# A change to a kernel

A Trainium2 kernel in raw Bass. Each change is traced through the code before it is run; then its result is given, and at the end why.

## The inputs

From the reference program:

~~~python
D_MODEL = 1024
BATCH = 1
SEQ = 512
DEPTH = 1
GRID_W = 64
HEAD_DIM = 64
ATTN_HEADS = 8
ATTN_KV_HEADS = 2
ATTN_GROUP = ATTN_HEADS // ATTN_KV_HEADS
ROPE_THETA = 10000.0
Q_BLOCK = 128
HGRN_HEADS = 8
HGRN_KEY_DIM = 64
HGRN_VAL_DIM = 64
HGRN_CHUNK = 32
ATTN_WIDTH = ATTN_HEADS * HEAD_DIM
KV_WIDTH = ATTN_KV_HEADS * HEAD_DIM
HGRN_KW = HGRN_HEADS * HGRN_KEY_DIM
HGRN_VW = HGRN_HEADS * HGRN_VAL_DIM
D_FF = 2816
NORM_EPS = 1e-6
IN_SPLITS = (ATTN_WIDTH, KV_WIDTH, KV_WIDTH, HGRN_KW, HGRN_KW, HGRN_KW, HGRN_VW, HGRN_VW, D_MODEL, D_MODEL)
IN_WIDTH = 3 * KV_WIDTH + ATTN_WIDTH - KV_WIDTH + 3 * HGRN_KW + 2 * HGRN_VW + 2 * D_MODEL
kernel_name = "hybrid_gqa_axial_hgrn2_macaron"
_drawn_inputs = setup_inputs
def setup_inputs(seed: int = 0) -> dict:
    key = jax.random.key(seed)
    ks = jax.random.split(key, 20)
    f32 = jnp.float32
    def w(k, shape, fan_in):
        return jax.random.normal(k, shape, f32) * (fan_in ** -0.5)
    def gain(k, shape):
        return 1.0 + 0.02 * jax.random.normal(k, shape, f32)
    return {
        "x": jax.random.normal(ks[0], (BATCH, SEQ, D_MODEL), f32),
        "ffn1_norm_g": gain(ks[1], (DEPTH, D_MODEL)),
        "ffn1_w_gate": w(ks[2], (DEPTH, D_MODEL, D_FF), D_MODEL),
        "ffn1_w_up": w(ks[3], (DEPTH, D_MODEL, D_FF), D_MODEL),
        "ffn1_w_down": w(ks[4], (DEPTH, D_FF, D_MODEL), D_FF),
        "mix_norm_g": gain(ks[5], (DEPTH, D_MODEL)),
        "w_in": w(ks[6], (DEPTH, D_MODEL, IN_WIDTH), D_MODEL),
        "q_norm_g": gain(ks[7], (DEPTH, HEAD_DIM)),
        "k_norm_g": gain(ks[8], (DEPTH, HEAD_DIM)),
        "hgrn_lb_logits": 0.1 * jax.random.normal(ks[9], (2, DEPTH + 1, HGRN_KW), f32),
        "hgrn_out_norm_g": gain(ks[10], (DEPTH, HGRN_VW)),
        "w_branch_attn": w(ks[11], (DEPTH, ATTN_WIDTH, D_MODEL), ATTN_WIDTH),
        "w_branch_hgrn": w(ks[12], (DEPTH, HGRN_VW, D_MODEL), HGRN_VW),
        "w_out": w(ks[13], (DEPTH, D_MODEL, D_MODEL), D_MODEL),
        "ffn2_norm_g": gain(ks[14], (DEPTH, D_MODEL)),
        "ffn2_w_gate": w(ks[15], (DEPTH, D_MODEL, D_FF), D_MODEL),
        "ffn2_w_up": w(ks[16], (DEPTH, D_MODEL, D_FF), D_MODEL),
        "ffn2_w_down": w(ks[17], (DEPTH, D_FF, D_MODEL), D_FF),
        "final_norm_g": gain(ks[18], (D_MODEL,)),
    }
def setup_inputs(seed=0):
    import zlib
    import numpy as np
    out = dict(_drawn_inputs(seed))
    spreads = {}
    factors = {'ffn1_norm_g': 5.869,
     'mix_norm_g': 5.759,
     'q_norm_g': 8.0,
     'k_norm_g': 8.0,
     'hgrn_lb_logits': 8.0,
     'hgrn_out_norm_g': 8.0,
     'ffn2_norm_g': 7.548,
     'final_norm_g': 2.91}
    for name, (base, spread) in spreads.items():
        noise = np.random.default_rng([zlib.crc32(name.encode()), seed]).standard_normal(out[name].shape)
        drawn = base * np.exp(spread * noise) if base else spread * noise
        out[name] = __import__('jax').numpy.asarray(drawn.astype(out[name].dtype))
    for name, factor in factors.items():
        out[name] = (out[name] * factor).astype(out[name].dtype)
    return out
~~~

## The kernel

This version passes the check below. Parts that the changes do not touch are left out, as marked.

~~~python
from contextlib import ExitStack
import numpy as np
import concourse.bass as bass
from concourse import mybir
F32 = mybir.dt.float32
F32R = mybir.dt.float32r
I32 = mybir.dt.int32
U32 = mybir.dt.uint32
ALU = mybir.AluOpType
ACT = mybir.ActivationFunctionType
AX = mybir.AxisListType
P = 128
D, S, FF = 1024, 512, 2816
HD = 64
NH, NKV = 8, 2
HH = 8
CHUNK = 32
SUPER = 2 * CHUNK
NSUP = S // SUPER
EPS = 1e-6
ROOT_D = D ** -0.5
KT = D // P
FT = FF // P
ST = S // P
# ... lines 25 to 27 left out
PAIRS = HH // 2
# ... lines 29 to 40 left out
V_TILES = {i: w for w, i in enumerate(i for i, (kind, _) in enumerate(PROJ) if kind in ("av", "hi"))}
# ... lines 42 to 46 left out
TILES = 2 * PAIRS
SCRATCH = 2048
ITEMS = 4 * ST
MIX_CONSTS = [("cos", S), ("sin", S), ("keep", S), ("mask", 2 * SUPER), ("head_mean", P)]
MIX_COLS = sum(w for _, w in MIX_CONSTS)
def build(nc, xT_in, up1, down1, proj, gates, branch, wout, up2, down2, mix_const, small_const, gains, gain_row, lb_logits, x_spill, out):
    with ExitStack() as ctx:
        def sb(name, shape, dt=F32):
            return ctx.enter_context(nc.sbuf_tensor(name, shape, dt))
        def sem(name):
            return ctx.enter_context(nc.semaphore(name))
        small = sb("small", [P, 2 * P])
        ones, ident = small[:, 0:P], small[:, P:2 * P]
# ... lines 60 to 66 left out
        tok_sum = sb("tok_sum", [P, ST, 2])
        tok_b, tok_v, tok_y, tok_t = (sb(n, [P, ST]) for n in ("tok_b", "tok_v", "tok_y", "tok_t"))
# ... lines 69 to 84 left out
        def at(name, kib, shape, dt=F32):
            n = 4 * int(np.prod(shape[1:]))
            assert kib * 1024 + n <= REGION, name
            return nc.alloc_sbuf_tensor_at(name, shape, dt, offset=region_at + int(kib * 1024))
        assert ffn_words * 4 <= 88 * 1024
        g_hi, g_lo = at("g_hi", 0, [P, FT, S], F32R), at("g_lo", 44, [P, FT, S], F32R)
        rs_t = at("rs_t", 94, [P, S])
        gn, sg, un = at("gn", 88, [P, S]), at("sg", 90, [P, S]), at("un", 92, [P, S])
        x_tok = at("x_tok", 94, [P, ST, D])
        out_gain = xT[:, 0:2, :].rearrange("p a b -> p (a b)")
        forget = at("forget", 0, [P, HH, S])
        yb = at("yb", 0, [P, 2 * PAIRS, S], F32R)
        ya_hi, ya_lo = at("ya_hi", 16, [P, 4, S], F32R), at("ya_lo", 24, [P, 4, S], F32R)
        hq, hgate = at("hq", 32, [P, 4, S]), at("hgate", 40, [P, 4, S])
        v_h = at("v_h", 48, [P, ST, S])
        consts = at("consts", 56, [P, MIX_COLS])
        c = {}
        col = 0
        for name, width in MIX_CONSTS:
            c[name] = consts[:, col:col + width]
            col += width
        qk = at("qk", 64, [P, 5, S])
        v_a = at("v_a", 74, [P, ST, P])
        prob = at("prob", 76, [P, 2, S])
        prob_t0 = nc.alloc_sbuf_tensor_at("prob_t0", [P, ST, 4, P], F32, offset=big_at + 2 * 4 * S)
        prob_t1 = [nc.alloc_sbuf_tensor_at("prob_t1a", [P, ST // 2, 4, P], F32, offset=big_at + 6 * 4 * S),
                   at("prob_t1b", 56, [P, ST // 2, 4, P])]
        q_cos = prob
        q_swap = [at("q_swap0", 16, [P, S]), at("q_swap1", 18, [P, S])]
        v_tmp = at("v_tmp", 85, [P, S])
        q_sq, q_ms, q_rs, q_t = (at(n, 87 + 2 * i, [P, S]) for i, n in enumerate(("q_sq", "q_ms", "q_rs", "q_t")))
        silu_tmp = [q_sq, q_ms, q_rs, q_t]
        k_in = [at("k_in0", 64, [P, S]), sq_sum]
        b_cum = [at("b_cum0", 66, [P, S]), at("b_cum1", 68, [P, S])]
        q_pad = [at("q_pad0", 78, [P, 7, S])[:, 0:7:6, :], xT[:, 6:8, :]]
        k_sc = [at("k_sc0", 70, [P, S]), at("k_sc1", 72, [P, S])]
# ... lines 121 to 127 stand in the diff
        decay = [at("decay0", 104, [P, S])[:], at("decay1", 106, [P, S])[:]]
        spare = at("spare", 108, [P, 1, S])
        o_ms, o_rs = at("o_ms", 92, [P, S]), at("o_rs", 94, [P, S])
        o_t = at("o_t", 56, [P, S])
        o_u = at("o_u", 58, [P, S])
        m_hi, m_lo = at("m_hi", 66, [P, KT, S], F32R), at("m_lo", 48, [P, KT, S], F32R)
        places = {"x": xT, "hq": hq, "hgate": hgate, "spare": spare, "k_in0": k_in[0][:].unsqueeze(1),
                  "k_in1": k_in[1][:].unsqueeze(1)}
        gate_at = [places[name][:, n, :] for name, n in GATE_PLACES]
        ps = ctx.enter_context(nc.psum_tensor("ps", [P, 8, S], F32))
        OUT_BANKS = (5, 7)
        UP_BANKS, RES_BANKS, MEAN_BANK, Y_BANKS = (0, 2), 4, 6, (6, 7)
        XT_BANKS, TOK_BANKS = (4, 5, 7), (4, 0)
        raw_loaded = [sem(f"raw_loaded{i}") for i in range(RAW_SLOTS)]
        x_loaded = [sem(f"x_loaded{n}") for n in range(KT)]
        const_loaded, small_loaded, mix_loaded = sem("const_loaded"), sem("small_loaded"), sem("mix_loaded")
        hi_done, lo_done, unit_done = sem("hi_done"), sem("lo_done"), sem("unit_done")
        x_done, sq_done, sum_done = sem("x_done"), sem("sq_done"), sem("sum_done")
        hh_done, h_done, mean_done = sem("hh_done"), sem("h_done"), sem("mean_done")
        rv_done, rln_done, ry_done, rs_done = sem("rv_done"), sem("rln_done"), sem("ry_done"), sem("rs_done")
        gate_read, up_read, sig_done = sem("gate_read"), sem("up_read"), sem("sig_done")
        prod_done, act_done, ghi_done, glo_done = sem("prod_done"), sem("act_done"), sem("ghi_done"), sem("glo_done")
        dve_seq, act_seq, pool_seq = sem("dve_seq"), sem("act_seq"), sem("pool_seq")
        lb_loaded, lb_exp, lb_ready = sem("lb_loaded"), sem("lb_exp"), sem("lb_ready")
        proj_read = sem("proj_read")
        vt_done, vn_done = sem("vt_done"), sem("vn_done")
        qsq_done, qms_done, qeps_done, qr_done = sem("qsq_done"), sem("qms_done"), sem("qeps_done"), sem("qr_done")
        cos_done = sem("cos_done")
        qn_done, rope_done = sem("qn_done"), sem("rope_done")
        qswap_done = [sem(f"qswap_done{i}") for i in range(2)]
        s_done, nm_done, p_done, pt_done = sem("s_done"), sem("nm_done"), sem("p_done"), sem("pt_done")
        pta_done, ptb_done, pv_done = sem("pta_done"), sem("ptb_done"), sem("pv_done")
        inv_done, pn_done, yahi_done, yalo_done = sem("inv_done"), sem("pn_done"), sem("yahi_done"), sem("yalo_done")
        fs_done, sl_done, sil_done = sem("fs_done"), sem("sl_done"), sem("sil_done")
        k_done, lf_done, b_done = sem("k_done"), sem("lf_done"), sem("b_done")
        d1_done, edge_done = sem("d1_done"), sem("edge_done")
        fd_done, fac_done, kfar_done, qfar_done = sem("fd_done"), sem("fac_done"), sem("kfar_done"), sem("qfar_done")
        e5_done = sem("e5_done")
# ... lines 166 to 172 stand in the diff
        oeps_done, or_done, on_done, ybhi_done, yblo_done = (sem(n) for n in (
            "oeps_done", "or_done", "on_done", "ybhi_done", "yblo_done"))
        spilled, x_back, sgate_done = sem("spilled"), sem("x_back"), sem("sgate_done")
        br_read, m_done, mhi_done, mlo_done = sem("br_read"), sem("m_done"), sem("mhi_done"), sem("mlo_done")
        xt_done, xtok_done, grow_loaded = sem("xt_done"), sem("xtok_done"), sem("grow_loaded")
        tok_done, res_done, tsq_done, tgain_done = sem("tok_done"), sem("res_done"), sem("tsq_done"), sem("tgain_done")
        tv_done, tln_done, ty_done, trs_done = sem("tv_done"), sem("tln_done"), sem("ty_done"), sem("trs_done")
        out_dve, out_act, out_stored = sem("out_dve"), sem("out_act"), sem("out_stored")
        part_loaded = [[sem(f"part_loaded{i}{h}") for i in range(2)] for h in range(3)]
        first_hi, first_lo, warm_ready = sem("first_hi"), sem("first_lo"), sem("warm_ready")
        FIRST_UNITS, PARTS, PART, WARM, WARM_BANK = 2, 4, UW // 4, 11, 7
        PART_BEHIND = [1, 3, 4]
        RAW_CREDIT, W_CREDIT, BANK_CREDIT = RAW_SLOTS, W_SLOTS, 2
        head_rows = (slice(0, HD), slice(HD, P))
        block = ctx.enter_context(nc.Block())
        last = UNITS - 1
        @block.sync
        def _(sp):
            def x_part(n):
                sp.dma_start(xT[:, n, :], xT_in[:, n, :]).then_inc(x_loaded[n], 16)
            def weight_part(i, h):
                part = slice(PART * h, PART * (h + 1))
                done = raw_loaded[i] if h == PARTS - 1 else part_loaded[h][i]
                sp.dma_start(raw[:, i, part], up1[i, :, part]).then_inc(done, 16)
            sp.dma_start(gain[:], gains).then_inc(const_loaded, 16)
            x_part(0)
            x_part(2)
            weight_part(1, 1)
            x_part(4)
            for h in (2, 3):
# ... lines 203 to 230 left out
            for t in range(ST):
                if t < ST - 1:
# ... lines 233 to 236 left out
            sp.wait_ge(out_stored, 16 * 2 * ST)
        @block.gpsimd
        def _(pool):
# ... lines 240 to 250 left out
            for d in range(2):
                nc.gpsimd.memset(decay[d], 0.0).then_inc(zero_done, 1)
            for masked in sc_m:
                nc.gpsimd.memset(masked[:], 0.0).then_inc(zero_done, 1)
# ... lines 255 to 261 left out
            def spans(u):
# ... lines 263 to 267 left out
                shape = [P, NSUP, 2, 2]
                nc.gpsimd.tensor_tensor(span[:, u % 2, :, :, :].rearrange("p e n m -> p n e m"), ends.unsqueeze(3).to_broadcast(shape),
                                        mids.unsqueeze(2).to_broadcast(shape), ALU.subtract).then_inc(fd_done, 1)
            def query(u):
                pool.wait_ge(e1_done, u + 1)
                pool.wait_ge(sil_done, u // 2 + 1)
                nc.gpsimd.tensor_tensor(q_sc[:], q_sc[:], hq[:, u // 2, :], ALU.mult).then_inc(qs_done, 1)
                pool.wait_ge(qs_done, u + 1)
                pool.wait_ge(fac_done, u + 1)
                late = 1 - u % 2
                nc.gpsimd.tensor_tensor(kq_far[:, :, late, :], supers(q_sc[:])[:, :, CHUNK * late:CHUNK * (late + 1)],
                                        far_q[:, u % 2, :].unsqueeze(2).to_broadcast([P, NSUP, CHUNK]), ALU.mult).then_inc(qfar_done, 1)
            def key_to_end(u):
                pool.wait_ge(ks_done, u + 1)
                pool.wait_ge(fac_done, u + 1)
                if u == 0:
                    pool.wait_ge(pt_done, 2 * ITEMS)
                else:
                    pool.wait_ge(kt_done, u)
                by_chunk = lambda t: t.rearrange("p (m c) -> p m c", c=CHUNK)
                nc.gpsimd.tensor_tensor(by_chunk(k_end[:]), by_chunk(k_sc[u % 2][:]),
                                        growth[:, u % 2, 1 - u % 2, :, :].rearrange("p n m -> p (n m)").unsqueeze(2)
                                        .to_broadcast([P, 2 * NSUP, CHUNK]), ALU.mult).then_inc(ke_done, 1)
            def gate_outputs(t):
                pool.wait_ge(osq_done, t + 1)
                pool.wait_ge(sil_done, HH)
                nc.gpsimd.tensor_tensor(o_t[:], o_t[:], hgate[:, t, :], ALU.mult).then_inc(og_done, 1)
            pool.wait_ge(sil_done, HH)
            pool.wait_ge(pt_done, 2 * ITEMS)
            nc.gpsimd.memset(q_pad[0], 0.0).then_inc(pad_zeroed, 1)
            spans(0)
            query(0)
# ... lines 300 to 307 stand in the diff
            for u in range(TILES - 1):
                query(u + 1)
                key_to_end(u + 1)
                if u and u % 2 == 0:
                    gate_outputs(u // 2 - 1)
                if u + 2 < TILES:
                    spans(u + 2)
            gate_outputs(PAIRS - 1)
            pool.wait_ge(mean_done, 2)
            for n in range(KT):
                accumulate(n == 0, 16 + n)
            pool.wait_ge(grow_loaded, 16)
            for t in range(ST):
                pool.wait_ge(tsq_done, t + 1)
                nc.gpsimd.tensor_tensor(x_tok[:, t, 0:S], x_tok[:, t, 0:S], out_gain[:, 0:S], ALU.mult).then_inc(tgain_done, 1)
        @block.scalar
        def _(act):
            A = nc.scalar.activation
            for i in range(FIRST_UNITS):
                act.dma_start(raw[:, i, 0:PART], up1[i, :, 0:PART]).then_inc(part_loaded[0][i], 16)
            nc.scalar.preload_act_table_set("natural_log_exp_and_others")
            act.dma_start(xT[:, 1, :], xT_in[:, 1, :]).then_inc(x_loaded[1], 16)
            act.dma_start(raw[:, 0, PART:2 * PART], up1[0, :, PART:2 * PART]).then_inc(part_loaded[1][0], 16)
            act.dma_start(xT[:, 3, :], xT_in[:, 3, :]).then_inc(x_loaded[3], 16)
            act.sem_inc(unit_done, W_CREDIT)
            act.sem_inc(hi_done, FIRST_UNITS)
            def split_hi(cst, it=0, width=None):
                if isinstance(it, int):
                    if cst + 4 * it > last:
                        return
                    width = WIDTH[cst + 4 * it]
                act.wait_ge(raw_loaded[cst % 2], 16 * (cst // 2 + 1) + 32 * it)
                act.wait_ge(unit_done, cst + 1 + 4 * it)
                A(w_hi[:, cst % 4, 0:width], raw[:, cst % 2, 0:width], ACT.Copy).then_inc(hi_done, 1)
            def x_tile(r, it, q, split):
# ... lines 343 to 347 left out
                if split:
                    A(h_hi[:, n, :], xT[:, n, :], ACT.Copy,
                      scale=gain[:, bass.ds(8 * r + n, 1)]).then_inc(hh_done, 1)
            def x_to_tokens(groups):
                for g in groups:
                    act.wait_ge(xt_done, g + 1)
                    A(x_tok[:, g // 2, S * (g % 2):S * (g % 2 + 1)], ps[:, XT_BANKS[g % 3], :], ACT.Copy).then_inc(xtok_done, 1)
            def down_tokens():
# ... lines 356 to 359 left out
                for t in range(ST):
# ... lines 361 to 364 left out
                for t in range(ST):
                    act.wait_ge(res_done, ST + t + 1)
# ... lines 367 to 370 left out
                    act.wait_ge(tsq_done, ST + t + 1)
                    A(tok_y[:, t:t + 1], tok_sum[:, t, 1:2], ACT.Ln, bias=tok_b[:, t:t + 1]).then_inc(tln_done, 1)
# ... lines 373 to 376 left out
                    A(x_tok[:, t, 0:S], x_tok[:, t, 0:S], ACT.Copy, scale=tok_y[:, t:t + 1]).then_inc(out_act, 1)
                act.wait_ge(out_act, ST)
                act.dma_start(out[ST - 1, :, 0:S], x_tok[:, ST - 1, 0:S]).then_inc(out_stored, 16)
            def rms_estimate(m):
                act.wait_ge(mean_done, m + 1)
                A(sq[:], ps[:, MEAN_BANK, :], ACT.Copy, scale=1.0 / D, bias=EPS).then_inc(rv_done, 1)
# ... lines 383 to 386 left out
            def ffn(k):
                base, f0 = BASE[f"up{k}"], FT * (k - 1)
                def up_body(it, first=False, groups=()):
                    for q in range(2):
# ... lines 391 to 401 left out
                        A(g_hi[:, 2 * it + q, :], un[:], ACT.Copy).then_inc(ghi_done, 1)
# ... lines 403 to 427 left out
            def first_parts(h):
                part = slice(PART * h, PART * (h + 1))
                for i in range(FIRST_UNITS):
                    act.wait_ge(raw_loaded[i] if h == PARTS - 1 else part_loaded[h][i], 16)
                    A(w_hi[:, i, part], raw[:, i, part], ACT.Copy).then_inc(first_hi, 1)
            first_parts(0)
            act.wait_ge(const_loaded, 16)
            for n in range(KT):
                act.wait_ge(x_loaded[n], 16)
                A(h_hi[:, n, :], xT[:, n, :], ACT.Copy, scale=gain[:, n:n + 1]).then_inc(hh_done, 1)
# ... lines 438 to 446 left out
            def prob_t_copy(q):
# ... lines 448 to 452 left out
                A(prob_t0[:, :, q % 4, :], ps[:, 4, :].rearrange("p (j c) -> p j c", c=P), ACT.Copy).then_inc(pta_done, 1)
            def exp_scores(q):
                for a in range(2):
# ... lines 456 to 458 left out
                    A(prob[:, a, :], ps[:, 2 + a, :], ACT.Exp, bias=neg_max[:, q, a:a + 1],
                      accum_out=prob_sum[:, q, a:a + 1]).then_inc(p_done, 1)
            def normalize_probs(q):
                act.wait_ge(inv_done, q + 1)
                for a in range(2):
                    A(prob[:, a, :], prob[:, a, :], ACT.Copy, scale=inv_sum[:, q, a:a + 1]).then_inc(pn_done, 1)
            def y_hi(t):
                act.wait_ge(pv_done, t + 1)
                A(ya_hi[:, t, :], ps[:, Y_BANKS[t % 2], :], ACT.Copy).then_inc(yahi_done, 1)
# ... lines 468 to 480 left out
            for i, (kind, t) in enumerate(PROJ):
# ... lines 482 to 484 left out
                if 3 <= i <= 7:
# ... lines 486 to 489 left out
                    A(q_ms[:], ps[:, 4, :], ACT.Copy, bias=EPS).then_inc(qeps_done, 1)
# ... lines 491 to 507 left out
                if w is not None:
                    act.wait_ge(vt_done, w + 1)
                    vt = ps[:, 7, :].rearrange("p (a b) -> p a b", b=P)
                    A(v_a[:] if w == 0 else v_h[:, :, P * (w - 1):P * w], vt, ACT.Copy).then_inc(vn_done, 1)
# ... lines 512 to 519 left out
            def log_f(u):
                if u >= 2:
                    act.wait_ge(ks_done, u - 1)
                else:
                    act.wait_ge(s_done, 2 * ITEMS)
                act.wait_ge(fs_done, u + 1)
                A(k_in[u % 2][:], forget[:, u, :], ACT.Identity, bias=one_minus_lb[:, u:u + 1],
                  scale=lb_minus_one[:, u:u + 1]).then_inc(k_done, 1)
                A(forget[:, u, :], forget[:, u, :], ACT.Ln, bias=lb[:, u:u + 1], scale=one_minus_lb[:, u:u + 1]).then_inc(lf_done, 1)
            def exponentials(u):
                act.wait_ge(d1_done, u + 1)
                if u == 0:
                    act.wait_ge(pv_done, PAIRS)
                    act.wait_ge(zero_done, 4)
                if u:
                    act.wait_ge(sc_done, u)
                    act.wait_ge(qe_done, 2 * u)
                b, first, end = b_cum[u % 2], (1, 0)[u % 2], (SUPER - 1, 0)[u % 2]
                A(q_sc[:], k_sc[u % 2][:], ACT.Exp).then_inc(e1_done, 1)
                act.wait_ge(fd_done, u + 1)
                d, b3 = u % 2, b[:].rearrange("p (n c) -> p n c", c=SUPER)
                A(far_q[:, d, :], span[:, d, d, :, 1 - d], ACT.Exp, scale=-1.0)
                A(growth[:, d, :, :, :], span[:, d, :, :, :], ACT.Exp).then_inc(fac_done, 1)
                A(edge[:, d, :, :], b3[:, :, 16:49:32] if d else b3[:, :, 15:48:32], ACT.Exp).then_inc(edge_done, 1)
                act.wait_ge(e1_done, u + 1)
                A(k_sc[u % 2][:], k_sc[u % 2][:], ACT.Exp, scale=-1.0).then_inc(e2_done, 1)
                if u >= 2:
                    act.wait_ge(state_done, u - 1)
                n = slice(first, first + NSUP - 1)
                ends = b[:].rearrange("p (n c) -> p n c", c=SUPER)[:, n, end]
                A(decay[u % 2].rearrange("p (e n) -> p e n", n=NSUP)[:, :, n],
# ... lines 551 to 557 stand in the diff
                act.wait_ge(act_seq, 5 + t + 1)
                A(o_rs[:], o_rs[:], ACT.Exp, scale=-0.5).then_inc(or_done, 1)
                act.wait_ge(or_done, t + 1)
                if t:
                    act.wait_ge(yblo_done, t)
                A(o_u[:], o_rs[:], ACT.Square).then_inc(oy_done, 1)
            def yb_hi(t):
                act.wait_ge(on_done, t + 1)
                A(yb[:, 2 * t, :], o_u[:], ACT.Copy).then_inc(ybhi_done, 1)
            def keys_to_sbuf(u):
# ... lines 568 to 577 stand in the diff
                    act.wait_ge(on_done, t)
                for a, rows in enumerate(head_rows):
                    out = o_t[rows, :].rearrange("p (q j b c) -> p q j b c", q=2, j=2, c=SUPER)
                    for j, from_rows in enumerate(head_rows):
                        A(out[:, :, j, :, :], ps[from_rows, OUT_BANKS[0]:OUT_BANKS[1] + 1:2, P * a:P * (a + 1)]
                          .rearrange("p b (q c) -> p q b c", c=SUPER), ACT.Copy).then_inc(ocp_done, 1)
                act.wait_ge(ocp_done, 4 * t + 4)
                A(o_ms[:], o_t[:], ACT.Square).then_inc(osq_done, 1)
            g0, g1 = GATES_ATTN
            sigmoids()
            log_f(0)
            split_hi(gate_base + g0 + AHEAD)
            split_hi(gate_base + g1 + AHEAD)
            exponentials(0)
            log_f(1)
            y_hi(3)
            for g in GATES_SILU:
                split_hi(gate_base + g + AHEAD)
# ... lines 596 to 601 stand in the diff
                    split_hi(gate_base + g + AHEAD)
                if u + 2 < TILES:
                    log_f(u + 2)
                if u and u % 2 == 0:
                    norm_exp(u // 2 - 1)
                if u + 1 < TILES:
                    keys_to_sbuf(u + 1)
                for g in GATES_TILE[u][1:]:
                    split_hi(gate_base + g + AHEAD)
                if u % 2:
                    outputs_to_sbuf(u // 2)
                if u + 2 < TILES:
                    exponentials(u + 2)
                if u and u % 2 == 0:
                    yb_hi(u // 2 - 1)
            split_hi(gate_base + GATES_LAST[0] + AHEAD)
            norm_mean(PAIRS - 1)
            norm_exp(PAIRS - 1)
            yb_hi(PAIRS - 1)
            split_hi(gate_base + GATES_LAST[1] + AHEAD)
            base = BASE["branch"]
            for n in range(KT):
                split_hi(base + n + AHEAD)
                for g in (2 * n, 2 * n + 1):
                    if g == 0:
                        act.wait_ge(proj_read, len(PROJ) + 2 * KT + BANK_CREDIT)
                    A(gate_at[g], gate_at[g], ACT.Sigmoid).then_inc(sgate_done, 1)
                act.wait_ge(m_done, n + 1)
                A(m_hi[:, n, :], gate_at[2 * n], ACT.Copy).then_inc(mhi_done, 1)
                if n == 4:
                    act.wait_ge(mlo_done, 4)
# ... lines 633 to 645 left out
        def _(dve):
            V = nc.vector
            seq = [0]
            def link(ins):
                seq[0] += 1
                ins.then_inc(dve_seq, 1)
# ... lines 652 to 686 left out
            def down_tokens():
# ... lines 688 to 690 left out
                dve.wait_ge(xtok_done, 2 * ST)
                dve.wait_ge(unit_done, base + half_units + W_CREDIT)
                for t in range(ST):
# ... lines 694 to 697 left out
                dve.wait_ge(tsq_done, ST)
                V.tensor_scalar(tok_b[:], tok_sum[:, :, 0], EPS, None, ALU.add).then_inc(tv_done, 1)
# ... lines 700 to 703 left out
                for t in range(ST):
# ... lines 705 to 709 left out
                    dve.wait_ge(tsq_done, ST + t + 1)
# ... lines 711 to 714 left out
                finish(ST - 1)
# ... lines 716 to 798 left out
            def lower_bound():
# ... lines 800 to 803 left out
                V.tensor_scalar(gq8[:], gain[:, 32:33], HD ** -0.5, None, ALU.mult)
# ... lines 805 to 818 left out
            for i, (kind, t) in enumerate(PROJ):
# ... lines 820 to 863 left out
            def cumulate(u):
# ... lines 865 to 870 left out
                tt(chunks(k_sc[u % 2][:]), b3, mid.unsqueeze(2).to_broadcast([P, 2 * NSUP, CHUNK]), ALU.subtract).then_inc(d1_done, 1)
            def normalize(t):
                dve.wait_ge(oy_done, t + 1)
                link(stt(o_u[:], o_u[:], -0.5, o_ms[:], ALU.mult, ALU.mult))
# ... lines 875 to 878 left out
            def yb_lo(t):
                dve.wait_ge(ybhi_done, t + 1)
                tt(yb[:, 2 * t + 1, :], o_u[:], yb[:, 2 * t, :].bitcast(F32), ALU.subtract).then_inc(yblo_done, 1)
                dve.wait_ge(yblo_done, t + 1)
            def query_key(u):
                par = u % 2
                dve.wait_ge(e2_done, u + 1)
                dve.wait_ge(k_done, u + 1)
                tt(k_sc[par][:], k_sc[par][:], k_in[par][:], ALU.mult).then_inc(ks_done, 1)
                dve.wait_ge(ks_done, u + 1)
                dve.wait_ge(fac_done, u + 1)
                tt(kq_far[:, :, par, :], supers(k_sc[par][:])[:, :, CHUNK * par:CHUNK * (par + 1)],
                   growth[:, par, par, :, par].unsqueeze(2).to_broadcast([P, NSUP, CHUNK]), ALU.mult).then_inc(kfar_done, 1)
            def query_from_edge(u):
                dve.wait_ge(edge_done, u + 1)
                dve.wait_ge(qs_done, u + 1)
                if u < 2:
                    dve.wait_ge(pad_zeroed, u + 1)
                if u >= 2:
                    dve.wait_ge(o_done, u - 1)
                for a, rows in enumerate(head_rows):
                    tt(chunks(q_pad[u % 2][rows, a, :]), chunks(q_sc[rows, :]),
                       edge[rows, u % 2, :, :].rearrange("p n m -> p (n m)").unsqueeze(2).to_broadcast([HD, 2 * NSUP, CHUNK]),
                       ALU.mult).then_inc(qe_done, 1)
            def mask_scores(u):
                dve.wait_ge(sc_done, u + 1)
                if u >= 2:
                    dve.wait_ge(o_done, u - 1)
                d = u % 2
                V.copy_predicated(sc_m[d][:], c["mask"][:, SUPER * d:SUPER * (d + 1)].bitcast(U32).unsqueeze(1).unsqueeze(1)
# ... lines 909 to 920 stand in the diff
            gate_evac(g0)
            for j in range(HH):
                silu(j)
            cumulate(0)
            gate_lo(g0)
            gate_evac(g1)
            gate_lo(g1)
            g2, g3, g4 = GATES_SILU
            gate_evac(g2)
            y_lo(3)
            query_key(0)
            query_from_edge(0)
            gate_lo(g2)
            gate_evac(g3)
            cumulate(1)
            gate_lo(g3)
            gate_lo(g4)
            gate_evac(g4)
            dve.wait_ge(zero_done, 4)
            for u in range(TILES):
                t, odd = u // 2, u % 2
                if odd and u + 1 < TILES:
                    query_key(u + 1)
                mask_scores(u)
                if not odd:
                    query_key(u + 1)
                scan_states(u)
                gate_lo(GATES_TILE[u][0])
                if odd and t:
                    yb_lo(t - 1)
                if u + 1 < TILES:
                    query_from_edge(u + 1)
                if u + 2 < TILES:
# ... lines 954 to 990 left out
        def _(pe):
            T = nc.tensor
            def product(bank, slot, tiles, moving_hi, moving_lo, first_wait=None, start=True, stop=True, off=0):
                for j in range(tiles):
# ... lines 995 to 997 left out
                    T.matmul(ps[:, bank, :], w_hi[:, slot, cols], moving_hi(j), start=start and j == 0, stop=False)
                    T.matmul(ps[:, bank, :], w_hi[:, slot, cols], moving_lo(j), start=False, stop=False)
                    ins = T.matmul(ps[:, bank, :], w_lo[:, slot, cols], moving_hi(j), start=False,
                                   stop=stop and j == tiles - 1)
                return ins
# ... lines 1003 to 1006 left out
            def mean(m):
# ... lines 1008 to 1010 left out
                T.matmul(ps[:, MEAN_BANK, :], ones, sq_sum[:], start=True, stop=True).then_inc(mean_done, 1)
            def x_transposes(g):
# ... lines 1013 to 1015 left out
                for i in range(4):
                    ins = T.transpose(ps[:, XT_BANKS[g % 3], P * i:P * (i + 1)], xT[:, 4 * half + i, P * t:P * (t + 1)], ident)
                ins.then_inc(xt_done, 1)
            def token_products(t, half, slot, kp, last=False):
                rows = slice(P * t, P * (t + 1))
                for i in range(2):
# ... lines 1022 to 1024 left out
                    T.matmul(ps[:, bank, :], g_hi[:, j, rows], w_hi[:, slot, cols], start=first, stop=False)
                    T.matmul(ps[:, bank, :], g_lo[:, j, rows], w_hi[:, slot, cols], start=False, stop=False)
                    ins = T.matmul(ps[:, bank, :], g_hi[:, j, rows], w_lo[:, slot, cols], start=False, stop=end)
                return ins
            def down_tokens():
                base, half_units = BASE["down2"], FT // 2
                pe.wait_ge(xtok_done, 2 * ST)
                for half in range(2):
# ... lines 1033 to 1035 left out
                    for kp in range(half_units - (2 if half else 0)):
# ... lines 1037 to 1040 left out
                        for t in range(ST):
                            ins = token_products(t, half, cst % 4, kp)
                        ins.then_inc(unit_done, 1)
                cst = base + FT - 2
                pe.wait_ge(lo_done, cst + 2 + RAW_CREDIT)
                for t in range(ST):
                    token_products(t, 1, cst % 4, half_units - 2)
                    token_products(t, 1, (cst + 1) % 4, half_units - 1).then_inc(tok_done, 1)
            def first_pair():
                banks = UP_BANKS
                for j in range(KT):
# ... lines 1052 to 1054 left out
                    for i, bank in enumerate(banks):
                        if new:
                            pe.wait_ge(first_hi, FIRST_UNITS * h + i + 1)
                        T.matmul(ps[:, bank, :], w_hi[:, i, cols], h_hi[:, j, :], start=j == 0, stop=False)
                    pe.wait_ge(h_done, j + 1)
                    for i, bank in enumerate(banks):
                        T.matmul(ps[:, bank, :], w_hi[:, i, cols], h_lo[:, j, :], start=False, stop=False)
                    for i, bank in enumerate(banks):
                        if new:
                            pe.wait_ge(first_lo, FIRST_UNITS * h + i + 1)
                        ins = T.matmul(ps[:, bank, :], w_lo[:, i, cols], h_hi[:, j, :], start=False, stop=j == KT - 1)
                        if j == KT - 1:
                            ins.then_inc(unit_done, 1)
# ... lines 1068 to 1106 left out
            for _ in range(WARM):
                T.matmul(ps[:, WARM_BANK, :], g_lo[:, 0, 0:P], g_lo[:, 0, :], start=True, stop=True)
            ffn(1)
            base = BASE["proj"]
            def scores(q):
# ... lines 1112 to 1114 left out
                for a in range(2):
                    if q:
                        pe.wait_ge(p_done, 2 * q - 1 + a)
                    rows = slice(HD * a, HD * (a + 1))
                    T.matmul(ps[:, 2 + a, :], qk[rows, 1 + t, P * qt:P * (qt + 1)], qk[rows, 0, :],
                             start=True, stop=True).then_inc(s_done, 1)
            def prob_transposes(q):
                for a in range(2):
# ... lines 1123 to 1127 left out
                    for j in range(ST):
                        ins = T.transpose(ps[:, 4 + a, P * j:P * (j + 1)], prob[:, a, P * j:P * (j + 1)], ident)
                    ins.then_inc(pt_done, 1)
            def weighted(t):
# ... lines 1132 to 1139 left out
                for j in range(ST):
                    for a, rows in enumerate(head_rows):
                        probs = prob_t1[j // 2][:, j % 2, :, :] if a else prob_t0[:, j, :, :]
                        ins = T.matmul(ps[rows, Y_BANKS[t % 2], :], v_a[:, j, rows], probs.rearrange("p s c -> p (s c)"),
                                       start=j == 0, stop=j == ST - 1)
                ins.then_inc(pv_done, 1)
# ... lines 1146 to 1152 left out
            for i, (kind, t) in enumerate(PROJ):
# ... lines 1154 to 1162 left out
                if w is not None:
                    pe.wait_ge(proj_read, i + BANK_CREDIT)
                    if w:
                        pe.wait_ge(vn_done, w)
                    for j in range(ST):
                        ins = T.transpose(ps[:, 7, P * j:P * (j + 1)], v_tmp[:, P * j:P * (j + 1)], ident)
                    ins.then_inc(vt_done, 1)
                if 2 <= i <= 6:
                    m = i - 2
                    pe.wait_ge(qsq_done, m + 1)
                    if m:
                        pe.wait_ge(qeps_done, m)
                    T.matmul(ps[:, 4, :], c["head_mean"], q_sq[:], start=True, stop=True).then_inc(qms_done, 1)
                items(i - FIRST_ITEM)
            def gate_unit(g):
                cst = BASE["gates"] + g
                pe.wait_ge(lo_done, cst + 1 + RAW_CREDIT)
                pe.wait_ge(proj_read, len(PROJ) + g + 1)
                h_unit(g % 2, cst).then_inc(unit_done, 1)
            def gate_first_half(g):
                cst = BASE["gates"] + g
                pe.wait_ge(lo_done, cst + 1 + RAW_CREDIT)
                pe.wait_ge(proj_read, len(PROJ) + g + 1)
                product(g % 2, cst % 4, KT // 2, lambda j: h_hi[:, j, :], lambda j: h_lo[:, j, :], stop=False)
            def gate_second_half(g):
                cst = BASE["gates"] + g
                product(g % 2, cst % 4, KT // 2, lambda j: h_hi[:, KT // 2 + j, :], lambda j: h_lo[:, KT // 2 + j, :],
                        start=False, off=KT // 2).then_inc(unit_done, 1)
            for q, g in zip(range(len(PROJ) - FIRST_ITEM, ITEMS + 3), GATES_ATTN):
                gate_unit(g)
                items(q)
            for g in GATES_SILU:
# ... lines 1195 to 1208 stand in the diff
            def chunk_scores(u):
                pe.wait_ge(qs_done, u + 1)
                pe.wait_ge(ks_done, u + 1)
                if u:
                    pe.wait_ge(scm_done, u)
                for n in range(NSUP):
                    cols, out = slice(SUPER * n, SUPER * (n + 1)), slice(SUPER * (n // 2), SUPER * (n // 2 + 1))
                    for a, rows in enumerate(head_rows):
                        T.matmul(ps[head_rows[n % 2], 2 + a, out], k_sc[u % 2][rows, cols], q_sc[rows, cols], start=True, stop=True)
                pe.wait_ge(kfar_done, u + 1)
                pe.wait_ge(qfar_done, u + 1)
                early, late = u % 2, 1 - u % 2
                for n in range(NSUP):
                    s0 = SUPER * (n % 2) + CHUNK * early
                    cols = slice(SUPER * (n // 2) + CHUNK * late, SUPER * (n // 2) + CHUNK * (late + 1))
                    for a, rows in enumerate(head_rows):
                        ins = T.matmul(ps[s0:s0 + CHUNK, 2 + a, cols], kq_far[rows, n, early, :], kq_far[rows, n, late, :],
# ... lines 1226 to 1242 stand in the diff
                pe.wait_ge(scm_done, u + 1)
                pe.wait_ge(qe_done, 2 * u + 2)
                pe.wait_ge(state_done, u + 1)
                if d == 0 and t:
                    pe.wait_ge(ocp_done, 4 * t)
                for a in range(2):
                    h = 2 * t + a
                    for n in range(NSUP):
                        j, tokens = n // 2, head_rows[n % 2]
                        at_col = P * a + SUPER * (j // 2)
                        T.matmul(ps[head_rows[j % 2], OUT_BANKS[n % 2], at_col:at_col + SUPER], v_h[tokens, j, HD * h:HD * (h + 1)],
                                 sc_m[d][tokens, a, j, :], start=d == 0 and a == 0 and n < 4, stop=False)
                for n in (0, 2, 1, 3, 4, 6, 5, 7):
                    if n == (NSUP - 1 if d else 0):
                        continue
                    j = n // 2
                    out = ps[head_rows[j % 2], OUT_BANKS[n % 2], 0:2 * P].rearrange("p (a q c) -> p a q c", a=2, c=SUPER)[:, :, j // 2, :]
                    ins = T.matmul(out, state[d][:, :, n + 1 if d else n - 1], q_pad[d][:, :, SUPER * n:SUPER * (n + 1)],
                                   start=False, stop=d == 1 and n >= 3)
                ins.then_inc(o_done, 1)
            key_transposes(0)
            chunk_scores(0)
            for u in range(TILES):
                contributions(u)
                gate_first_half(GATES_TILE[u][0])
                if u and u % 2 == 0:
                    mean_square(u // 2 - 1)
                gate_second_half(GATES_TILE[u][0])
                if u + 1 < TILES:
                    key_transposes(u + 1)
# ... lines 1273 to 1302 left out
def kernel(**inputs):
# ... lines 1304 to 1321 left out
    at, start = {}, 0
    for name, width in (("aq", NH * HD), ("ak", P), ("av", P), ("hq", S), ("ff", S), ("fb", S), ("hi", S), ("hg", S),
                        ("ga", D), ("gb", D)):
        at[name] = start
        start += width
    head = np.arange(HD)
    def cols(kind, t):
        if kind == "aq":
            return at["aq"] + np.concatenate([HD * t + head, HD * (t + 4) + head])
        if kind == "hf":
            return at[("ff", "fb")[t % 2]] + block(t // 2)
        return at[kind] + block(t)
    w_in = a["w_in"][0]
    proj = square_units(w_in, [cols(kind, t) for kind, t in PROJ])
    pair_rows = np.concatenate([np.concatenate([HD * t + head, HD * (t + 4) + head]) for t in range(4)])
# ... lines 1337 to 1341 left out
    def column_tiles(v):
        return v.reshape(-1, P).T
# ... lines 1344 to 1347 left out
    lb = a["hgrn_lb_logits"].reshape(2, 2, PAIRS, 2, HD).transpose(3, 4, 1, 2, 0).reshape(P, 2, HH)
    grid_w, n_freq = 64, HD // 4
# ... lines 1350 to 1353 left out
    cos = np.cos(ang).astype(np.float32)[:, p % 32].T
    sin = np.sin(ang).astype(np.float32)[:, p % 32].T * np.where(p % HD < 32, -1.0, 1.0)[:, None]
# ... lines 1356 to 1358 left out
    head_mean = (p[:, None] // HD == p[None] // HD) / HD
    consts = np.concatenate([cos, sin, keep, mask, head_mean], axis=1).astype(np.float32)
# ... lines 1361 to 1369 left out
    out = nc.dram_tensor("out_dram", (ST, P, D), F32, kind="ExternalOutput").ap()
# ... lines 1371 to 1374 left out
~~~

## The check

Each version is built for the chip and then run in the instruction-level simulator with its race detector on. The run must end, and the outputs must be finite and agree with the reference within bounds. A version can fail by a data race, a semaphore race, a deadlock, NaN or inf, wrong values, a read of memory that it has not written, or a refusal by the build. The simulator fills memory that was never written with NaN and refuses most reads of bytes that still belong to an earlier tile.

## Change 1, to the kernel above

~~~diff
--- before.py
+++ after.py
@@ -121,7 +121,7 @@
         q_sc, k_end = at("q_sc", 74, [P, S]), at("k_end", 76, [P, S])
         span, growth = at("span", 63, [P, 2, 2, NSUP, 2]), at("growth", 63.25, [P, 2, 2, NSUP, 2])
         edge, far_q = at("edge", 63.5, [P, 2, NSUP, 2]), at("far_q", 63.625, [P, 2, NSUP])
-        k_nat = [at("k_nat0", 80, [P, ST, P]), at("k_nat1", 88, [P, ST, P])]
+        k_nat, con_sb = at("k_nat", 80, [P, ST, P]), at("con_sb", 88, [P, HD * NSUP])
         kq_far = at("kq_far", 82, [P, NSUP, 2, CHUNK])
         state = [at("state0", 84, [P, HD, NSUP]), at("state1", 86, [P, HD, NSUP])]
         sc_m = [at("sc_m0", 96, [P, 2, ST, SUPER]), at("sc_m1", 98, [P, 2, ST, SUPER])]
@@ -166,7 +166,7 @@
         e1_done, e2_done = sem("e1_done"), sem("e2_done")
         qs_done, ks_done, ke_done, qe_done = sem("qs_done"), sem("ks_done"), sem("ke_done"), sem("qe_done")
         sc_done, scm_done, kt_done, kn_done = sem("sc_done"), sem("scm_done"), sem("kt_done"), sem("kn_done")
-        zero_done, con_done, state_done = sem("zero_done"), sem("con_done"), sem("state_done")
+        zero_done, con_done, ccp_done, state_done = sem("zero_done"), sem("con_done"), sem("ccp_done"), sem("state_done")
         o_done, osq_done, oms_done = sem("o_done"), sem("osq_done"), sem("oms_done")
         ocp_done, pad_zeroed = sem("ocp_done"), sem("pad_zeroed")
         oy_done, og_done = sem("oy_done"), sem("og_done")
@@ -300,8 +300,6 @@
             key_to_end(0)
             pool.wait_ge(sil_done, HH)
             pool.wait_ge(pv_done, PAIRS)
-            for masked in k_nat:
-                nc.gpsimd.memset(masked[:], 0.0).then_inc(zero_done, 1)
             pool.wait_ge(spilled, 16)
             nc.gpsimd.memset(q_pad[1], 0.0).then_inc(pad_zeroed, 1)
             spans(1)
@@ -551,7 +549,7 @@
                   ends.unsqueeze(1).to_broadcast([P, HD, NSUP - 1]), ACT.Exp).then_inc(e5_done, 1)
             def norm_mean(t):
                 act.wait_ge(oms_done, t + 1)
-                A(o_ms[:], ps[:, 6, :], ACT.Copy, bias=EPS).then_inc(oeps_done, 1)
+                A(o_ms[:], ps[:, 4, :], ACT.Copy, bias=EPS).then_inc(oeps_done, 1)
             def norm_exp(t):
                 act.wait_ge(oeps_done, t + 1)
                 A(o_rs[:], o_ms[:], ACT.Ln).then_inc(act_seq, 1)
@@ -568,10 +566,13 @@
                 act.wait_ge(kt_done, u + 1)
                 if u:
                     act.wait_ge(con_done, u)
-                else:
-                    act.wait_ge(zero_done, 6)
-                for b, tokens in enumerate(head_rows):
-                    A(k_nat[b][tokens, :, :].rearrange("p j c -> p (j c)"), ps[tokens, 6, :], ACT.Copy).then_inc(kn_done, 1)
+                A(k_nat[:].rearrange("p j c -> p (j c)"), ps[:, 6, :], ACT.Copy).then_inc(kn_done, 1)
+            def contributions_to_sbuf(u):
+                act.wait_ge(con_done, u + 1)
+                if u:
+                    act.wait_ge(state_done, u)
+                A(con_sb[:].rearrange("p (e j b) -> p b j e", j=ST, b=2),
+                  ps[:, 2:4, S // 2:S].rearrange("p b (j e) -> p b j e", e=HD), ACT.Copy).then_inc(ccp_done, 1)
             def outputs_to_sbuf(t):
                 act.wait_ge(o_done, 2 * t + 2)
                 if t:
@@ -596,6 +597,7 @@
             keys_to_sbuf(0)
             exponentials(1)
             for u in range(TILES):
+                contributions_to_sbuf(u)
                 if u and u % 2 == 0:
                     norm_mean(u // 2 - 1)
                 for g in GATES_TILE[u][:1]:
@@ -909,12 +911,12 @@
                                   .to_broadcast([P, 2, ST, SUPER]),
                                   ps[:, 2:4, 0:S // 2].rearrange("p a (j b) -> p a j b", b=SUPER)).then_inc(scm_done, 1)
             def scan_states(u):
-                dve.wait_ge(con_done, u + 1)
+                dve.wait_ge(ccp_done, u + 1)
                 dve.wait_ge(e5_done, u + 1)
                 if u >= 2:
                     dve.wait_ge(o_done, u - 1)
                 turn = slice(None, None, -1 if u % 2 else 1)
-                con, flat = ps[:, 4, :], state[u % 2][:].rearrange("p e n -> p (e n)")
+                con, flat = con_sb[:], state[u % 2][:].rearrange("p e n -> p (e n)")
                 V.tensor_tensor_scan(flat[:, turn], decay[u % 2][:, turn], con[:, turn], 0.0, ALU.mult, ALU.add).then_inc(state_done, 1)
             g0, g1 = GATES_ATTN
             dve.wait_ge(s_done, 2 * ITEMS)
@@ -1195,14 +1197,11 @@
                 gate_unit(g)
             def mean_square(t):
                 pe.wait_ge(osq_done, t + 1)
-                pe.wait_ge(kn_done, 2 * min(2 * t + 3, TILES))
-                T.matmul(ps[:, 6, :], c["head_mean"], o_ms[:], start=True, stop=True).then_inc(oms_done, 1)
+                T.matmul(ps[:, 4, :], c["head_mean"], o_ms[:], start=True, stop=True).then_inc(oms_done, 1)
             def key_transposes(u):
                 pe.wait_ge(ke_done, u + 1)
-                if u >= 3 and u % 2:
-                    pe.wait_ge(oeps_done, u // 2)
                 if u:
-                    pe.wait_ge(kn_done, 2 * u)
+                    pe.wait_ge(kn_done, u)
                 for j in range(ST):
                     ins = T.transpose(ps[:, 6, P * j:P * (j + 1)], k_end[:, P * j:P * (j + 1)], ident)
                 ins.then_inc(kt_done, 1)
@@ -1226,17 +1225,17 @@
                                        start=True, stop=True)
                 ins.then_inc(sc_done, 1)
             def contributions(u):
-                pe.wait_ge(kn_done, 2 * u + 2)
+                pe.wait_ge(kn_done, u + 1)
                 if u == 0:
                     pe.wait_ge(vn_done, 5)
                 if u:
-                    pe.wait_ge(state_done, u)
+                    pe.wait_ge(ccp_done, u)
                 for n in range(NSUP):
-                    j = n // 2
+                    j, tokens = n // 2, head_rows[n % 2]
                     for a, rows in enumerate(head_rows):
                         h = u // 2 * 2 + a
-                        ins = T.matmul(ps[rows, 4, :].rearrange("p (e n) -> p e n", n=NSUP)[:, :, n],
-                                       k_nat[n % 2][:, j, HD * a:HD * (a + 1)], v_h[:, j, HD * h:HD * (h + 1)], start=True, stop=True)
+                        ins = T.matmul(ps[rows, 2 + n % 2, S // 2 + HD * j:S // 2 + HD * (j + 1)],
+                                       k_nat[tokens, j, HD * a:HD * (a + 1)], v_h[tokens, j, HD * h:HD * (h + 1)], start=True, stop=True)
                 ins.then_inc(con_done, 1)
             def outputs(u):
                 t, d = u // 2, u % 2
~~~

### Trace

1. The hunks, in order.
- Allocation: two `k_nat` buffers become one at 80 KiB; new `con_sb` [P, 512] fp32 at 88 KiB.
- Semaphores: `ccp_done` is added.
- Pool: the two `k_nat` memsets go, with two `zero_done` increments.
- `norm_mean`: reads bank 4 instead of bank 6.
- `keys_to_sbuf`: one full copy of bank 6, `kn_done` +1 per trip, the `zero_done >= 6` wait goes. New `contributions_to_sbuf` copies `ps[:, 2:4, 256:512]` to `con_sb`.
- ACT loop: `contributions_to_sbuf(u)` opens each trip.
- `scan_states`: waits `ccp_done`, reads `con_sb`.
- `mean_square`: writes bank 4, loses its `kn_done` wait. `key_transposes`: loses the `oeps_done` wait, waits `kn_done >= u`.
- `contributions`: waits `kn_done >= u + 1` and `ccp_done >= u`; 64-row operands; output in banks 2 and 3, columns 256 to 511.

2. Counts. TILES = 8, NSUP = 8, ST = 4. `kn_done` reaches u + 1 after `keys_to_sbuf(u)`: `contributions(0)` needs 1, `contributions(7)` needs 8, `key_transposes(7)` needs 7. These match. `zero_done` now ends at 4 (two `decay`, two `sc_m`); the remaining printed waits ask for 4.

3. Layout. For n = 5, j = 2, `tokens` is rows 64:128, the output is bank 3, columns 384:448. Token 64·5 = 320 lies in transpose block 2 at partition 64, so `k_nat[64:128, 2, ...]` holds super-chunk 5. The copy maps source (b, j, e) to flat e·8 + j·2 + b, which is e·NSUP + n, the order the scan expects. Every column 256:512 of both banks is written on both row halves, so the copy reads nothing unwritten. Each matmul is `start=True, stop=True`; clearing bits leaves data in place. Row tile 0 goes to bank 2 and row tile 64 to bank 3, so different row tiles do not share a bank. ScalarE may read PSUM in fp32, and the scan's SBUF inputs all start at partition 0.

4. Memory at 80 and 88 KiB. `k_nat` covers 80–82, as `k_nat0` did; `con_sb` covers 88–90, as `k_nat1` did. The 88–90 range was `gn`, and overlaps `q_sq` (87–89) and `q_ms` (89–91), which serve as `silu_tmp`. Is the first ACT write ordered after those readers without `zero_done >= 6`? Pool waits `sil_done >= HH` and `pt_done >= 2 * ITEMS` before `key_to_end(0)`, which increments `ke_done`; PE waits on it, increments `kt_done`; ACT waits `kt_done >= 1`. That chain covers both buffers. `pv_done >= PAIRS` is waited in `exponentials(0)`. `v_tmp` at 85–87 is untouched. `q_pad0` uses only slices 0 and 6 (78–80, 90–92). Reuse of `con_sb` is closed by `act.wait_ge(state_done, u)`.

5. Bank 6 and bank 4. Bank 6 now has only transposes and the key copy: `kt_done` orders write before read, `kn_done >= u` orders read before the next write. Bank 4: `mean_square(t)` follows `norm_mean(t-1)`? It waits `osq_done >= t + 1`; that Square is issued in `outputs_to_sbuf(t)` at trip 2t+1, after `act.wait_ge(on_done, t)`, and `on_done` derives from `normalize`, `norm_exp` and `oeps_done >= t`. The read of the previous mean has therefore finished.

6. In the tile loop banks 2 and 3 now have four users: PE `chunk_scores` writes columns 0:256, DVE `mask_scores` reads `ps[:, 2:4, 0:S // 2]` on all 128 partitions, PE `contributions` writes columns 256:512, ACT `contributions_to_sbuf` reads them on all 128 partitions. The Trainium skill, page "PSUM — Partial Sum Buffer", states that two different engines on one bank × quadrant at once collide, at disjoint columns too and reader against reader too, and that guarding must be by bank, not by address. Each pair needs a semaphore order.

7. Trip 0 on PE: `key_transposes(0)`, `chunk_scores(0)` (increments `sc_done` to 1), then `contributions(0)`. Its waits are `kn_done >= 1` and `vn_done >= 5` only. DVE `mask_scores(0)` waits `sc_done >= 1` and `zero_done >= 4`, then reads banks 2 and 3 and increments `scm_done`. Does `contributions(0)` wait for that read? It carries no `scm_done` wait. Can `kn_done >= 1` imply it? `keys_to_sbuf(0)` waits `kt_done >= 1`, produced before `chunk_scores(0)`; the earlier ACT waits (`d1_done` 1, `fd_done` 1, `fs_done` 2) come from work ahead of `mask_scores(0)`. The `split_hi` waits on `unit_done` come from PE units issued before `key_transposes(0)`. Conversely, `mask_scores(0)` has no `con_done` wait. So sixteen matmuls write banks 2 and 3 right behind the increment that releases the DVE read of the same banks, all four quadrants, with nothing between them.

8. Trip 0, ACT against DVE. `contributions_to_sbuf(0)` waits `con_done >= 1` only. Before it `exponentials(1)` waits `sc_done >= 1`, `qe_done >= 2`, `d1_done >= 2`; on DVE `query_from_edge(0)` and `cumulate(1)` precede `mask_scores(0)`. No order with `scm_done` follows. The ACT read and DVE read of banks 2 and 3 are unordered as well.

9. Middle and last trips. `contributions(u)` waits `ccp_done >= u`, which orders it after the ACT read of trip u−1, and `kn_done >= u + 1`. The call of `chunk_scores(u + 1)` lies in left-out lines; its printed waits are `qs_done`, `ks_done`, `scm_done >= u`, `kfar_done`, `qfar_done`. For u = 3, `mask_scores(3)` waits `sc_done >= 4` and `o_done >= 2`; `contributions(3)` waits `kn_done >= 4`, `ccp_done >= 3`. Neither names the other's semaphore, and u = 7 has the same form. The unordered pair of step 7 recurs on every trip as far as the printed waits go.

10. Deadlock? ACT trip 0 waits `con_done >= 1`, which needs `keys_to_sbuf(0)`, already issued. DVE `scan_states(0)` waits `ccp_done >= 1` and `e5_done >= 1`, both reachable. For u = 1, ACT waits `con_done >= 2` and `state_done >= 1`; PE needs `kn_done >= 2` from ACT trip 0 and `ccp_done >= 1`. For odd u DVE runs `query_key(u + 1)` before the scan, needing `exponentials(u + 1)`, issued in ACT trip u−1, ahead of the copy. No cycle appears in the printed lines.

11. Weighing. Counts, layout, SBUF reuse and banks 4 and 6 close. Banks 2 and 3 do not: from trip 0 the PE writes of `contributions(0)` and the DVE read in `mask_scores(0)` share bank and quadrant with no semaphore either way, and the ACT read adds a second unordered pair. The bytes are disjoint, so values could survive a simulated run, but the check counts a bank conflict as a race. The forecast is a PSUM bank conflict in the first trip of the tile loop.

Verdict before the run: it fails with a data race (chance of passing: 14 in 100).

### Result

The version failed with a data race.

~~~text
PsumBankConflict: PSUM bank conflict (core 0): DVE READ(ps) and the earlier PE WRITE(ps) both use PSUM bank 2, partitions 0-31, and nothing orders them: the earlier instruction is PE instruction #2603 and engine DVE is only synchronized with PE instructions through #2594.
Prior Instruction I-5190 :  PE Matmult out=[dt.float32@ps_set+1408:[[4096, 64], [1, 64]]] in=[dt.float32@v_h_62_set+1024:[[2048, 64], [1, 64]], dt.float32@k_nat_89_set+256:[[512, 64], [1, 64]]] start_tensor_calc=True stop_tensor_calc=True tile_size=(64, 64) tile_position=(0, 0) 
Current Instruction I-2703 : DVE CopyPredicated wait:S[sc_done]>=1 out=[dt.float32@sc_m0_94_set:[[512, 128], [1, 512]]] in=[dt.uint32@consts_63_set+1536:[[1792, 128], [0, 2], [0, 4], [1, 64]], dt.float32@ps_set+1024:[[4096, 128], [512, 2], [1, 256]]]  update:S[scm_done]++1
~~~

## Trying a fix

Steps 7 and 8 found it: PE #2603, `contributions(0)` at ps+1408, precedes the `sc_done`-released CopyPredicated in bank 2, partitions 0-31, covered only through #2594. `contributions` needs `scm_done`; `chunk_scores(u)` likewise needs `ccp_done >= u`, because its writes can meet ACT's read of trip u-1.

~~~diff
--- before.py
+++ after.py
@@ -1211,4 +1211,5 @@
                 if u:
                     pe.wait_ge(scm_done, u)
+                    pe.wait_ge(ccp_done, u)
                 for n in range(NSUP):
                     cols, out = slice(SUPER * n, SUPER * (n + 1)), slice(SUPER * (n // 2), SUPER * (n // 2 + 1))
@@ -1227,4 +1228,5 @@
             def contributions(u):
                 pe.wait_ge(kn_done, u + 1)
+                pe.wait_ge(scm_done, u + 1)
                 if u == 0:
                     pe.wait_ge(vn_done, 5)
~~~

Banks 2 and 3 now pass in a ring: scores, DVE mask, contributions, ACT copy, next scores. ACT's read follows the mask through `con_done`. The new waits could deadlock, but `mask_scores(u)` needs only scores u, `o_done >= u - 1` and, for odd u, exponentials issued in ACT trip u-1. The left-out calls likely keep that order. The remaining risk is a hidden conflict on bank 4, whose later users are partly left out. Chance of passing: 85 in 100.

The patched version passed the check.

The run confirms values, counts and the absence of a deadlock (simulator only, not a chip). The patch cures the fault and keeps the change. It gives up overlap of `contributions(u)` with the mask and of the next scores with ACT's copy. Neither wait was tested alone. "needs only" is too narrow: for odd u `query_key(u + 1)` also waits `k_done`, and the DVE work queued ahead of the mask has waits of its own, such as `ccp_done >= u` in `scan_states(u - 1)`. The forecast guessed at left-out call order. No other place to mend shows.

## Why change 1 failed

The rule comes from the Trainium skill, page "PSUM — Partial Sum Buffer": two engines on one bank × quadrant need a semaphore order, even at disjoint columns. The same DVE read stood in the original kernel, where contributions went to bank 4 and `sc_done` and `scm_done` ordered it against `chunk_scores`.

By that page a chip would be harmed when the accesses overlap: a `PSUM_COLLISION` error, and mostly wrong data for the reader (not run).

The trace in hindsight. Step 7 decided it, with the right pair, banks and trip.

Step 5, "Bank 6 now has only transposes and the key copy", is false outside the tile loop: `MEAN_BANK` is 6 and `Y_BANKS` is (6, 7). Step 9 gives "`scm_done >= u`" for `chunk_scores(u + 1)`; that call waits `scm_done >= u + 1`.

Left-out lines carried several claims, among them step 5 on where `on_done` is incremented, step 7 on which units the `split_hi` waits name (`AHEAD` is not printed), step 8 on the waits in `spans`. The message settles that nothing unseen orders the trip-0 pair. The patched version ran all trips and passed, which bears out the layout of step 3 and the counts of step 2. No run reported step 8's pair. The trace never named a third pair, the ACT copy of trip u against the writes of `chunk_scores(u + 1)`. No printed wait orders it before the patch, and the patch's first added wait does; no run reported it either.

To carry over. When a change moves a matmul output into the free columns of a PSUM bank already in use, list every engine that touches that bank × quadrant, within a loop trip and from one trip to the next, and find a semaphore chain for each pair of accesses by different engines; disjoint columns give no protection.
